# A change to a kernel

A Trainium2 kernel in Tile for eight cores. Each change is traced through the code before it is run; then its result is given, and at the end why.

## The inputs

From the reference program:

~~~python
D_MODEL = 1024
BATCH = 1
SEQ = 2048
DEPTH = 1
CHUNK = 64
HEAD_DIM = 64
ROPE_THETA = 10000.0
EPS = 1e-6
NEG = -1e30
MIX_W = D_MODEL
SWA_WIDTH = MIX_W // 2
SWA_Q_HEADS = SWA_WIDTH // HEAD_DIM
SWA_KV_HEADS = 2
SWA_GROUP = SWA_Q_HEADS // SWA_KV_HEADS
SWA_WINDOW = 128
SWA_WIN_CHUNKS = SWA_WINDOW // CHUNK
DIFF_WIDTH = MIX_W - SWA_WIDTH
DIFF_V_DIM = 2 * HEAD_DIM
DIFF_HEADS = DIFF_WIDTH // DIFF_V_DIM
Q_BLOCK = 128
D_FF = -(-8 * D_MODEL // (3 * 256)) * 256
IN_WIDTHS = [SWA_Q_HEADS * HEAD_DIM, SWA_KV_HEADS * HEAD_DIM, SWA_KV_HEADS * HEAD_DIM,
             DIFF_HEADS * 2 * HEAD_DIM, DIFF_HEADS * 2 * HEAD_DIM, DIFF_HEADS * DIFF_V_DIM]
IN_W = sum(IN_WIDTHS)
IN_SPLITS = [int(v) for v in np.cumsum(IN_WIDTHS)[:-1]]
kernel_name = "hybrid_swa_sink_diff_attn_block"
_drawn_inputs = setup_float32
def setup_float32(seed: int = 0) -> dict:
    key = jax.random.key(0)
    ks = jax.random.split(key, 16)
    nrm = lambda k, shape, scale: jax.random.normal(k, shape, dtype=jnp.float32) * scale
    gain = lambda k, shape: 1.0 + 0.02 * jax.random.normal(k, shape, dtype=jnp.float32)
    return {
        "x": nrm(ks[0], (BATCH, SEQ, D_MODEL), 1.0),
        "w_in": nrm(ks[1], (DEPTH, D_MODEL, IN_W), D_MODEL ** -0.5),
        "swa_sinks": nrm(ks[2], (DEPTH, SWA_Q_HEADS), 1.0),
        "diff_lambda_q1": nrm(ks[3], (DEPTH, HEAD_DIM), 0.1),
        "diff_lambda_k1": nrm(ks[4], (DEPTH, HEAD_DIM), 0.1),
        "diff_lambda_q2": nrm(ks[5], (DEPTH, HEAD_DIM), 0.1),
        "diff_lambda_k2": nrm(ks[6], (DEPTH, HEAD_DIM), 0.1),
        "diff_subln": gain(ks[7], (DEPTH, DIFF_V_DIM)),
        "w_out": nrm(ks[8], (DEPTH, MIX_W, D_MODEL), MIX_W ** -0.5),
        "norm_mix_pre": gain(ks[9], (DEPTH, D_MODEL)),
        "norm_mix_post": gain(ks[10], (DEPTH, D_MODEL)),
        "norm_ffn_pre": gain(ks[11], (DEPTH, D_MODEL)),
        "norm_ffn_post": gain(ks[12], (DEPTH, D_MODEL)),
        "w_gate": nrm(ks[13], (DEPTH, D_MODEL, D_FF), D_MODEL ** -0.5),
        "w_up": nrm(ks[14], (DEPTH, D_MODEL, D_FF), D_MODEL ** -0.5),
        "w_down": nrm(ks[15], (DEPTH, D_FF, D_MODEL), D_FF ** -0.5),
    }
def setup_float32(seed=0):
    import zlib
    import numpy as np
    out = dict(_drawn_inputs(seed))
    spreads = {}
    factors = {'swa_sinks': 8.0,
     'diff_lambda_q2': 8.0,
     'diff_subln': 3.296,
     'norm_mix_post': 3.53,
     'norm_ffn_pre': 3.402,
     'norm_ffn_post': 5.009}
    for name, (base, spread) in spreads.items():
        noise = np.random.default_rng([zlib.crc32(name.encode()), seed]).standard_normal(out[name].shape)
        drawn = base * np.exp(spread * noise) if base else spread * noise
        out[name] = __import__('jax').numpy.asarray(drawn.astype(out[name].dtype))
    for name, factor in factors.items():
        out[name] = (out[name] * factor).astype(out[name].dtype)
    return out
def setup_inputs():
    return {k: jnp.asarray(v).astype(jnp.bfloat16) for k, v in setup_float32(0).items()}
~~~

## The kernel

This version passes the check below.

~~~python
import math
from contextlib import ExitStack
import numpy as np
import ml_dtypes
import concourse.bass as bass
from concourse import mybir
from concourse.libnrt import PhysicalAddress, get_dma_mask_from_physical, logical_to_physical_core_id
BF = mybir.dt.bfloat16
F32 = mybir.dt.float32
I32 = mybir.dt.int32
AF = mybir.ActivationFunctionType
OP = mybir.AluOpType
AX = mybir.AxisListType
PSUM = bass.MemoryType.PSUM
GROUPS = [list(range(8))]
D = 1024
DFF = 2816
EPS = 1e-6
NEG = -30000.0
BIG = -1.0e30
LOW, HIGH = 1.0e-26, 1.0e26
SCALE = 0.125
LAMBDA_INIT = 0.2
def input_shard_spec():
    return {}
def _tables():
    inv = (1.0 / (10000.0 ** (np.arange(0, 64, 2, dtype=np.float32) / 64))).astype(np.float32)
    ang = np.arange(2048, dtype=np.float32)[:, None] * inv[None, :]
    cos, sin = np.cos(ang), np.sin(ang)
    cosd = np.concatenate([cos, cos, cos, cos], axis=1).T
    sind = np.concatenate([sin, sin, sin, sin], axis=1).T
    rope = np.zeros((8, 128, 2, 4, 64), np.float32)
    mask = np.zeros((8, 128, 2), np.float32)
    for c in range(8):
        for i in range(4):
            own = (8 * i + c) * 64
            rope[c, :, 0, i] = cosd[:, own:own + 64]
            rope[c, :, 1, i] = sind[:, own:own + 64]
        mask[c, :, 0] = np.where(np.arange(128) // 16 <= c, 1.0, 0.0)
        if c == 0:
            mask[c, :64, 1] = NEG
    ident = np.eye(128, dtype=np.float32)
    perm = np.zeros((128, 128), np.float32)
    for b in (0, 64):
        for d in range(32):
            perm[b + d + 32, b + d] = -1.0
            perm[b + d, b + d + 32] = 1.0
    edge = np.zeros((8, 128, 68), np.float32)
    for c in range(8):
        for tq in range(2):
            e = edge[c, :, 32 * tq:32 * tq + 32].reshape(128, 4, 8)
            e[:64, 2 * tq, c + 1:] = BIG
            e[:64, 2 * tq + 1:] = BIG
            e[64:, 2 * tq + 1, c + 1:] = BIG
            e[64:, 2 * tq + 2:] = BIG
    edge[0, :, 64] = BIG
    const = np.stack([ident, perm], axis=1)
    bf = ml_dtypes.bfloat16
    return rope.reshape(8, 128, 512).astype(bf), mask, const.astype(bf), edge
def kernel(tc, ins, outs):
    nc = tc.nc
    out = outs[0][0]
    x = ins["x"][0]
    w_in = ins["w_in"][0].rearrange("(k p) n -> p k n", p=128)
    w_out = ins["w_out"][0]
    w_gate = ins["w_gate"][0].rearrange("(k p) n -> p k n", p=128)
    w_up = ins["w_up"][0].rearrange("(k p) n -> p k n", p=128)
    w_down = ins["w_down"][0].rearrange("(f p) n -> p f n", p=128)
    rope_np, mask_np, const_np, edge_np = _tables()
    rope_d = nc.inline_tensor(rope_np, name="rope_tab")
    mask_d = nc.inline_tensor(mask_np, name="mask_tab")
    edge_d = nc.inline_tensor(edge_np, name="edge_tab")
    const_d = nc.inline_tensor(const_np, name="const_tab")
    pid_act = nc.scalar.partition_id()
    pid_pl = nc.gpsimd.partition_id()
    with ExitStack() as st:
        pool = lambda name, bufs=1, **kw: st.enter_context(tc.tile_pool(name=name, bufs=bufs, **kw))
        per = pool("per")
        wpool = pool("w")
        slots = [wpool.tile([128, 4096], BF, name=f"w{n}") for n in range(11)]
        turn_w = [0]
        psx = pool("psx", 2, space=PSUM)
        psy = pool("psy", 2, space=PSUM)
        psb = pool("psb", 2, space=PSUM)
        small = pool("small", 4)
        turn = [0]
        def bank(name="ps", which=None):
            if which is None:
                turn[0] ^= 1
                which = turn[0]
            return (psx if which == 0 else psy).tile([128, 512], F32, tag="xy"[which], name=name)
        def wtile(shape):
            size = int(np.prod(shape[1:]))
            names = "abcd"[:len(shape) - 1]
            flat = slots[turn_w[0] % len(slots)][:, 0:size]
            turn_w[0] += 1
            return flat.rearrange(f"p ({' '.join(names)}) -> p {' '.join(names)}",
                                  **dict(zip(names, shape[1:])))
        const = per.tile([128, 2, 128], BF, name="const")
        ident, perm = const[:, 0, :], const[:, 1, :]
        x_own = per.tile([128, 2, D], BF, name="x_own")
        kall = per.tile([128, 8, 1024], BF, name="kall")
        vall = per.tile([128, 8, 2 * 516], BF, name="vall")
        mask = per.tile([128, 2], F32, name="mask")
        gains = per.tile([128, 17], F32, name="gains")
        gpost = per.tile([128, 2, D], BF, name="gpost")
        lam = per.tile([128, 2], F32, name="lam")
        esink = per.tile([128, 4], F32, name="esink")
        sums = per.tile([128, 32], F32, name="sums")
        odT = per.tile([128, 4, 256], BF, name="odT")
        oaT = per.tile([128, 4, 256], BF, name="oaT")
        pnr = pool("pnr", 1)
        st_p1 = ExitStack()
        atp = pool("atp")
        p1 = st_p1.enter_context(tc.tile_pool(name="p1", bufs=1))
        p1r = st_p1.enter_context(tc.tile_pool(name="p1r", bufs=3))
        rope = p1.tile([128, 2, 4, 64], BF, name="rope")
        raw_g = p1.tile([8, 128], BF, name="raw_g")
        raw_g2 = p1.tile([9, 128], BF, name="raw_g2")
        w_kd = wtile([128, 8, 512])
        nc.sync.dma_start(out=w_kd[:, :, 0:256], in_=w_in[:, :, 1280:1536])
        pid_sp = nc.sync.partition_id()
        for t in range(2):
            for i2 in range(2):
                eng, pid = ((nc.sync, pid_sp), (nc.scalar, pid_act))[i2]
                eng.dma_start(
                    out=x_own[64 * i2:64 * i2 + 64, t, :],
                    in_=x[bass.ds(pid * 64 + (2 * t + i2) * 512, 64), :])
        nc.gpsimd.dma_start(out=const[:], in_=const_d[:, :, :])
        nc.gpsimd.dma_start(out=raw_g[0:8, :], in_=ins["norm_mix_pre"][0].rearrange("(k p) -> k p", p=128))
        nc.gpsimd.dma_start(out=raw_g2[0:8, :], in_=ins["norm_ffn_pre"][0].rearrange("(k p) -> k p", p=128))
        nc.gpsimd.dma_start(out=raw_g2[8:9, :], in_=ins["diff_subln"][0:1, :])
        nc.gpsimd.dma_start(out=mask[:], in_=mask_d[bass.ds(pid_pl, 1), :, :].rearrange("o p n -> (o p) n"))
        def load_w(tile_ap, src):
            return nc.sync.dma_start(out=tile_ap, in_=src)
        load_w(w_kd[:, :, 256:512], w_in[:, :, 1536:1792])
        nc.sync.dma_start(out=rope[:].rearrange("p a i r -> p (a i r)"),
                          in_=rope_d[bass.ds(pid_sp, 1), :, :].rearrange("o p n -> (o p) n"))
        w_vd = wtile([128, 8, 512])
        for b in range(2):
            load_w(w_vd[:, 4 * b:4 * b + 4], w_in[:, 4 * b:4 * b + 4, 1792:2304])
        w_kva = wtile([128, 8, 256])
        load_w(w_kva[:], w_in[:, :, 512:768])
        w_qd = wtile([128, 8, 512])
        for b in range(2):
            load_w(w_qd[:, :, b * 256:b * 256 + 256], w_in[:, :, 768 + b * 256:1024 + b * 256])
        w_qa = wtile([128, 8, 512])
        load_w(w_qa[:], w_in[:, :, 0:512])
        lamv = p1.tile([128, 4, 64], BF, name="lamv")
        sink = p1.tile([128, 8], BF, name="sink")
        load_w(sink[:], ins["swa_sinks"][0:1, :].to_broadcast([128, 8]))
        for n, key in enumerate(["diff_lambda_q1", "diff_lambda_k1", "diff_lambda_q2", "diff_lambda_k2"]):
            load_w(lamv[:, n, :], ins[key][0:1, :].to_broadcast([128, 64]))
        kloc = atp.tile([128, 16, 4, 16], BF, name="kloc")
        vloc = atp.tile([128, 2, 4, 129], BF, name="vloc")
        qbd = atp.tile([128, 4, 2, 256], BF, name="qbd")
        qabd = atp.tile([128, 2, 4, 256], BF, name="qabd")
        kvx = atp.tile([128, 2, 4, 2, 64], BF, name="kvx")
        hT = atp.tile([128, 8, 256], BF, name="hT")
        kva_loc = hT[:, 0:2, :]
        x1 = atp.tile([128, 2, D], F32, name="x1")
        kva_all = x1[:].rearrange("p a n -> p (a n)").bitcast(BF).rearrange("p (r m) -> p r m", r=8)
        kax = kvx[:, 0]
        va = atp.tile([128, 4, 2, 65], BF, name="va")
        ptw = [atp.tile([128, 2, 4, 128], BF, name=f"ptw{n}") for n in range(3)]
        ptd = [atp.tile([128, 4, 4, 128], BF, name=f"ptd{n}") for n in range(2)]
        ones = atp.tile([128, 128], F32, name="ones")
        wz = p1.tile([128, 512], BF, name="wz")
        nc.vector.memset(wz[:], 0.0)
        nc.vector.memset(ones[:], 1.0)
        nc.vector.memset(vloc[:, :, :, 128:129], 1.0)
        nc.vector.memset(va[:, :, :, 64:65], 1.0)
        nc.vector.memset(qbd[:], 0.0)
        nc.vector.memset(qabd[:], 0.0)
        mhalf = atp.tile([128, 2], F32, name="mhalf")
        nc.vector.memset(mhalf[:], -0.5)
        def rstd_of(ss, n, plus=None):
            w = ss.shape[1]
            ms = small.tile([128, w], F32, tag="ms", name="ms")
            if plus is None:
                nc.vector.tensor_scalar(out=ms[:], in0=ss, scalar1=1.0 / n, scalar2=EPS, op0=OP.mult, op1=OP.add)
            else:
                tc.keep_in_program_order(nc.vector.scalar_tensor_tensor(
                    out=ms[:], in0=ss, scalar=1.0 / n, in1=plus, op0=OP.mult, op1=OP.add))
            y = small.tile([128, w], F32, tag="rs", name="rs")
            nc.gpsimd.tensor_tensor(out=y[:], in0=ms[:], in1=mhalf[:, 0:w], op=OP.pow)
            return y
        def rstd_halves(ss):
            part = small.tile([128, 1], F32, tag="part", name="part")
            nc.vector.tensor_scalar(out=part[:], in0=ss[:, 0:1], scalar1=1.0 / D, scalar2=EPS, op0=OP.mult, op1=OP.add)
            return rstd_of(ss[:, 1:2], D, plus=part[:])
        warm = psb.tile([128, 1024], F32, tag="b", name="warm")
        for n in range(8):
            nc.tensor.matmul(warm[:, 0:512], lhsT=wz[:, 0:128], rhs=wz[:], start=True, stop=True)
        def load_gains(raw, lo, n):
            gps_bf = bank("gps")[:].bitcast(BF)
            nc.tensor.transpose(gps_bf[:, 0:n], raw[:], ident[0:n, 0:n])
            nc.vector.tensor_copy(gains[:, lo:lo + n], gps_bf[:, 0:n])
        load_gains(raw_g, 0, 8)
        xo = p1.tile([128, 8, 256], BF, name="xo")
        scale_b = p1.tile([128, 256], F32, name="scale_b")
        rs_rows = {}
        sq_rows = {}
        def row_sq(xt, key, t):
            if t == 0:
                sq_rows[key] = small.tile([128, 2], F32, tag="ssx", name="ssx")
            junk = p1.tile([128, D], BF, tag="junk", name="junk")
            tc.keep_in_program_order(
                nc.scalar.activation(junk[:], xt[:, t, :], AF.Square, accum_out=sq_rows[key][:, t:t + 1]))
        def row_scale(xt, key):
            ss = sq_rows[key]
            r = rstd_of(ss[:], D)
            keep = p1.tile([128, 2], F32, name=f"keep{key}")
            nc.vector.tensor_copy(keep[:], r[:])
            dg = p1.tile([128, 2, 128], F32, name=f"diag{key}")
            for t in range(2):
                nc.vector.tensor_scalar(out=dg[:, t, :], in0=ident, scalar1=keep[:, t:t + 1], scalar2=None, op0=OP.mult)
            rs_rows[key] = keep
            return dg
        def scale_rope(dg):
            rb = bank("rb")
            for t in range(2):
                nc.tensor.matmul(rb[:, t * 128:(t + 1) * 128], lhsT=ones[:], rhs=dg[:, t, :], start=True, stop=True)
            nc.vector.tensor_tensor(
                out=rope[:], in0=rope[:],
                in1=rb[:, 0:256].rearrange("p (i r) -> p i r", i=4).unsqueeze(1).to_broadcast([128, 2, 4, 64]), op=OP.mult)
            nc.scalar.copy(scale_b[:], rb[:, 0:256])
        def transpose_x(xt, t):
            tp = bank("tp")
            tpb = tp[:].bitcast(BF).rearrange("p (k n) -> p k n", k=8)
            for k in range(8):
                nc.tensor.transpose(tpb[:, k, :], xt[:, t, k * 128:(k + 1) * 128], ident)
            return tpb
        KS = 6
        for t in range(2):
            tpb = transpose_x(x_own, t)
            nc.vector.tensor_tensor(
                out=xo[:, 0:KS, t * 128:(t + 1) * 128], in0=tpb[:, 0:KS],
                in1=gains[:, 0:KS].unsqueeze(2).to_broadcast([128, KS, 128]), op=OP.mult)
            if t == 0:
                row_sq(x_own, "o", 0)
            for k in range(KS, 8):
                tc.keep_in_program_order(
                    nc.scalar.activation(xo[:, k, t * 128:(t + 1) * 128], tpb[:, k], AF.Copy, scale=gains[:, k:k + 1]))
        row_sq(x_own, "o", 1)
        dg_own = row_scale(x_own, "o")
        for tl in ptd:
            tc.keep_in_program_order(nc.gpsimd.memset(tl[:, :, :, 0:64], 0.0))
        cos2 = rope[:, 0].unsqueeze(1).to_broadcast([128, 2, 4, 64])
        sin2 = rope[:, 1].unsqueeze(1).to_broadcast([128, 2, 4, 64])
        def rope_start(ps):
            w = ps.shape[1]
            qb = p1r.tile([128, 512], BF, tag="qb", name="qb")[:, 0:w]
            nc.scalar.copy(qb, ps)
            return qb
        def rope_end(qb, cosv, sinv, dims, write):
            w = qb.shape[1]
            rot = bank("rot")[:, 0:w]
            nc.tensor.matmul(rot, lhsT=perm, rhs=qb, start=True, stop=True)
            t1 = p1r.tile([128, 512], BF, tag="t1", name="t1")[:, 0:w]
            t2 = p1r.tile([128, 512], BF, tag="t2", name="t2")[:, 0:w]
            v = lambda ap: ap.rearrange(dims[0], **dims[1])
            nc.vector.tensor_tensor(out=v(t1), in0=v(qb), in1=cosv, op=OP.mult)
            nc.vector.tensor_tensor(out=v(t2), in0=v(rot), in1=sinv, op=OP.mult)
            write(t1, t2)
        own_dims = ("p (b i r) -> p b i r", dict(b=2, i=4))
        def proj_T(w, b):
            ps = bank("pq")
            for j in range(2):
                h = 2 * b + j
                for k in range(8):
                    nc.tensor.matmul(ps[:, j * 256:(j + 1) * 256], lhsT=w[:, k, h * 128:(h + 1) * 128],
                                     rhs=xo[:, k, :], start=(k == 0), stop=(k == 7))
            return rope_start(ps[:])
        def wr_kd(b):
            def wr(t1, t2):
                nc.vector.tensor_tensor(out=kloc[:, :, 2 * b:2 * b + 2, :].rearrange("p j h t -> p h t j"),
                                        in0=t1.rearrange("p (h t j) -> p h t j", h=2, t=16),
                                        in1=t2.rearrange("p (h t j) -> p h t j", h=2, t=16), op=OP.add)
            return wr
        def wr_q(dst, b):
            def wr(t1, t2):
                for e in range(2):
                    sl = slice(64 * e, 64 * e + 64)
                    nc.vector.tensor_tensor(out=dst(b, e),
                                            in0=t1[sl, :].rearrange("p (a n) -> p a n", a=2),
                                            in1=t2[sl, :].rearrange("p (a n) -> p a n", a=2), op=OP.add)
            return wr
        dst_qa = lambda b, e: qabd[64 * b:64 * b + 64, b, e::2, :]
        dst_qd = lambda b, e: qbd[64 * e:64 * e + 64, 2 * b:2 * b + 2, e, :]
        with tc.collective(replica_groups=GROUPS, shared_outs=[kall[:], vall[:], kva_all], sems=3) as cc:
            q0 = proj_T(w_kd, 0)
            scale_rope(dg_own)
            q1 = proj_T(w_kd, 1)
            rope_end(q0, cos2, sin2, own_dims, wr_kd(0))
            pv = [bank("pv", t) for t in range(2)]
            def project_v(b):
                for t in range(2):
                    for k in range(4 * b, 4 * b + 4):
                        nc.tensor.matmul(pv[t][:], lhsT=xo[:, k, t * 128:(t + 1) * 128], rhs=w_vd[:, k, :],
                                         start=(k == 0), stop=(k == 7))
            project_v(0)
            rope_end(q1, cos2, sin2, own_dims, wr_kd(1))
            project_v(1)
            inc = cc.remote_dma_broadcast_einops(
                kall[:], kloc[:].rearrange("p j h t -> p (j h t)"), remote_sem=cc.sems[0],
                repeat="R p m -> S p R m")
            for t in range(2):
                ps = pv[t]
                nc.scalar.activation(vloc[:, t, :, 0:128], ps[:].rearrange("p (h d) -> p h d", h=4), AF.Copy,
                                     scale=rs_rows["o"][:, t:t + 1])
            cc.remote_dma_broadcast_einops(
                vall[:], vloc[:].rearrange("p t h d -> p (t h d)"), remote_sem=cc.sems[1],
                repeat="R (x r) m -> S (R r) x m", sizes={"r": 16})
            ps = bank("pka")
            for s in range(2):
                for k in range(8):
                    nc.tensor.matmul(ps[:, s * 256:s * 256 + 256], lhsT=w_kva[:, k, s * 128:s * 128 + 128],
                                     rhs=xo[:, k, :], start=(k == 0), stop=(k == 7))
            kq = rope_start(ps[:, 0:256])
            nc.vector.tensor_tensor(out=kva_loc[:, 1, :], in0=ps[:, 256:512], in1=scale_b[:], op=OP.mult)
            q0 = proj_T(w_qd, 0)
            def wr_ka(t1, t2):
                nc.vector.tensor_tensor(out=kva_loc[:, 0, :], in0=t1, in1=t2, op=OP.add)
            rope_end(kq, rope[:, 0], rope[:, 1], ("p (i r) -> p i r", dict(i=4)), wr_ka)
            cc.remote_dma_broadcast_einops(
                kva_all, kva_loc.rearrange("p s n -> p (s n)"), remote_sem=cc.sems[2], repeat="R p m -> S p R m")
            sent = cc.last_trigger
            cc.wait_inc(cc.sems[0], inc, acquire=[kall[:]])
            cc.wait_inc(cc.sems[1], inc, acquire=[vall[:]])
            cc.wait_inc(cc.sems[2], inc, acquire=[kva_all])
        kview = kall[:].rearrange("p r (j n) -> p (r j) n", j=16)
        count = {"d": 0, "w": 0}
        def unit_scores(tq, hp, i, qs):
            diag = i == 2 * tq + 1
            w = 64 if diag else 128
            lo = tq * 128 + 128 - w
            sps = psb.tile([128, 1024], F32, tag="b", name="sps")
            for a, q in enumerate(qs):
                for hh in range(2):
                    h = 2 * hp + hh
                    o = (a * 2 + hh) * 2 * w
                    nc.tensor.matmul(sps[:, o:o + 2 * w], lhsT=kview[:, :, h * 16 + i * 4 + q],
                                     rhs=qbd[:, h, :, lo:lo + w], start=True, stop=True)
            if diag:
                pt = ptd[count["d"] % 2]
                count["d"] += 1
                view = pt[:, :, :, 64:128]
                masked = view
            else:
                pt = ptw[count["w"] % 3]
                count["w"] += 1
                view = pt[:]
                masked = pt[:, :, :, 0:64] if i == 2 * tq else None
            nc.scalar.activation(view, sps[:].rearrange("p (a b n) -> p a b n", b=4, n=w), AF.Exp, scale=SCALE)
            if masked is not None:
                nc.vector.tensor_scalar(out=masked, in0=masked, scalar1=3.0e38, scalar2=mask[:, 0:1],
                                        op0=OP.min, op1=OP.mult)
            return pt
        units = []
        for tq in range(2):
            for hp in range(2):
                us = [(tq, hp, i, (2 * z, 2 * z + 1)) for i in range(2 * tq + 1) for z in range(2)]
                us.append((tq, hp, 2 * tq + 1, (0, 1, 2, 3)))
                units += [(u, n == 0, n == len(us) - 1) for n, u in enumerate(us)]
        q1 = proj_T(w_qd, 1)
        rope_end(q0, cos2, sin2, own_dims, wr_q(dst_qd, 0))
        a0 = proj_T(w_qa, 0)
        rope_end(q1, cos2, sin2, own_dims, wr_q(dst_qd, 1))
        ahead = [unit_scores(*units[0][0])]
        a1 = proj_T(w_qa, 1)
        ahead.append(unit_scores(*units[1][0]))
        load_gains(raw_g2, 8, 9)
        nc.vector.tensor_scalar(out=gains[:, 16:17], in0=gains[:, 16:17], scalar1=1.0 - LAMBDA_INIT,
                                scalar2=None, op0=OP.mult)
        rope_end(a0, cos2, sin2, own_dims, wr_q(dst_qa, 0))
        rope_end(a1, cos2, sin2, own_dims, wr_q(dst_qa, 1))
        nc.gpsimd.tensor_copy(kvx[:, :, :, 1, :], kva_loc.rearrange("p s (i r) -> p s i r", i=4))
        halo = nc.s_assert_within(((pid_pl + 7) % 8) * 512 + ((pid_pl + 7) // 8) * 64 - 64, 0, 3584)
        nc.gpsimd.tensor_copy(
            kvx[:, :, :, 0, :],
            kva_all.rearrange("p n m -> p (n m)")[:, bass.ds(halo, 512)].rearrange("p (s i r) -> p s i r", s=2, i=4))
        lprod = p1.tile([128, 2, 64], F32, name="lprod")
        es = p1.tile([128, 2, 2, 2], F32, name="es")
        nc.scalar.activation(es[:].rearrange("p a b c -> p (a b c)"), sink[:], AF.Exp)
        for j2 in range(2):
            sl = slice(64 * j2, 64 * j2 + 64)
            nc.vector.tensor_copy(esink[sl, :].rearrange("p (j e) -> p j e", j=2),
                                  es[sl, :, :, j2].rearrange("p e j -> p j e"))
        pta = [atp.tile([128, 2, 512], BF, name=f"pta{n}") for n in range(2)]
        def swa_scores(n):
            sps = psb.tile([128, 2, 512], F32, tag="b", name="sps")
            for i2 in range(2):
                nc.tensor.matmul(sps[:, i2, :], lhsT=kax[:, 2 * n + i2].rearrange("p b r -> p (b r)"),
                                 rhs=qabd[:].rearrange("p e j (i r) -> p i (e j) r", i=4)[:, 2 * n + i2],
                                 start=True, stop=True)
            if n == 0:
                nc.scalar.activation(pta[n][:, 0, :], sps[:, 0, :], AF.Exp, scale=SCALE, bias=mask[:, 1:2])
                nc.scalar.activation(pta[n][:, 1, :], sps[:, 1, :], AF.Exp, scale=SCALE)
            else:
                nc.scalar.activation(pta[n][:], sps[:], AF.Exp, scale=SCALE)
        def swa_load_v():
            tp = bank("tpv", 0)
            tpb = tp[:].bitcast(BF)
            for i in range(4):
                nc.tensor.transpose(tpb[:, i * 128:(i + 1) * 128], kvx[:, 1, i].rearrange("p b r -> p (b r)"), ident)
            nc.vector.tensor_copy(va[:, :, :, 0:64], tpb[:, 0:512].rearrange("p (i u d) -> p i u d", i=4, u=2))
        lv = lamv[:].rearrange("p (a b) n -> p a b n", b=2)
        nc.vector.tensor_tensor(out=lprod[:], in0=lv[:, :, 0, :], in1=lv[:, :, 1, :], op=OP.mult)
        lsum = p1.tile([128, 2], F32, name="lsum")
        nc.vector.tensor_reduce(out=lsum[:], in_=lprod[:], axis=AX.X, op=OP.add)
        nc.scalar.activation(lsum[:], lsum[:], AF.Exp)
        nc.vector.tensor_tensor(out=lam[:, 0:1], in0=lsum[:, 0:1], in1=lsum[:, 1:2], op=OP.subtract)
        nc.vector.tensor_scalar(out=lam[:, 1:2], in0=lam[:, 0:1], scalar1=-1.0, scalar2=-LAMBDA_INIT,
                                op0=OP.mult, op1=OP.add)
        st_p1.close()
        def after_send(ld):
            tc.add_manual_dep(ld.ins, sent.ins.name,
                              mybir.DependencyInfo(mybir.DependencyClass.Sync, mybir.DependencyReason.DATA),
                              reason="send first")
        for n, key in enumerate(["norm_mix_post", "norm_ffn_post"]):
            after_send(load_w(gpost[:, n, :], ins[key][0:1, :].to_broadcast([128, D])))
        wo_b = wtile([128, 4, 1024])
        after_send(load_w(wo_b[:], w_out[512:1024, :].rearrange("(h p) n -> p h n", p=128)))
        wo_a = wtile([128, 4, 1024])
        for e in range(2):
            after_send(load_w(wo_a[64 * e:64 * e + 64], w_out[256 * e:256 * e + 256, :].rearrange("(j d) n -> d j n", d=64)))
        wgu = []
        def load_gu(f):
            wt = wtile([128, 2, 8, 256])
            for n, w in enumerate((w_gate, w_up)):
                ld = load_w(wt[:, n], w[:, :, f * 256:(f + 1) * 256])
                if f < 9:
                    after_send(ld)
            wgu.append(wt)
        for f in range(9):
            load_gu(f)
        p2 = pool("p2", reuse_waits="tile")
        p2r = pool("p2r", 2, reuse_waits="tile")
        def unit_values(tq, hp, i, qs, pt, acc, first, last):
            for a, q in enumerate(qs):
                for hh in range(2):
                    for m in range(2):
                        nc.tensor.matmul(acc[hh][:, m, 0:129], lhsT=pt[:, a, 2 * hh + m, :],
                                         rhs=vall[:, (i % 2) * 4 + q, :].rearrange(
                                             "p (t h d) -> p t h d", t=2, h=4)[:, i // 2, 2 * hp + hh, :],
                                         start=(first and a == 0 and m == 0), stop=(last and a == len(qs) - 1),
                                         skip_group_check=True)
        def finish_heads(hp, tq, acc):
            od = p2r.tile([128, 2, 128], F32, tag="od", name="od")
            r = small.tile([128, 2, 2], F32, tag="rl", name="rl")
            l = sums[:, 8 * tq + 4 * hp:8 * tq + 4 * hp + 4]
            for hh in range(2):
                nc.vector.tensor_copy(l[:, 2 * hh:2 * hh + 2], acc[hh][:, :, 128])
            nc.vector.reciprocal(r[:].rearrange("p h m -> p (h m)"), l)
            nc.vector.tensor_tensor(out=r[:, :, 1], in0=r[:, :, 1], in1=lam[:, 1:2].to_broadcast([128, 2]), op=OP.mult)
            for hh in range(2):
                a = acc[hh]
                t1 = p2.tile([128, 128], F32, tag="ot", name="ot")
                nc.vector.tensor_scalar(out=t1[:], in0=a[:, 0, 0:128], scalar1=r[:, hh, 0:1], scalar2=None, op0=OP.mult)
                nc.vector.scalar_tensor_tensor(out=od[:, hh, :], in0=a[:, 1, 0:128], scalar=r[:, hh, 1:2], in1=t1[:],
                                               op0=OP.mult, op1=OP.add)
            sq = p2.tile([128, 2, 128], F32, tag="oj", name="oj")
            nc.vector.tensor_tensor(out=sq[:], in0=od[:], in1=od[:], op=OP.mult)
            ss = small.tile([128, 2], F32, tag="ss2", name="ss2")
            nc.vector.tensor_reduce(out=ss[:], in_=sq[:], axis=AX.X, op=OP.add)
            rr = rstd_of(ss[:], 128)
            ob = p2r.tile([128, 2, 128], BF, tag="ob", name="ob")
            for hh in range(2):
                nc.vector.tensor_scalar(out=ob[:, hh, :], in0=od[:, hh, :], scalar1=rr[:, hh:hh + 1], scalar2=None,
                                        op0=OP.mult)
            def evac():
                tp = bank("tpo", 1 - tq)
                tpb = tp[:].bitcast(BF)
                for hh in range(2):
                    nc.tensor.transpose(tpb[:, hh * 128:(hh + 1) * 128], ob[:, hh, :], ident)
                nc.vector.tensor_scalar(
                    out=odT[:, 2 * hp:2 * hp + 2, tq * 128:(tq + 1) * 128],
                    in0=tpb[:, 0:256].rearrange("p (h n) -> p h n", h=2),
                    scalar1=gains[:, 16:17], scalar2=None, op0=OP.mult)
            evac.ob = ob
            return evac
        oa = p2.tile([128, 4, 2, 2, 64], BF, name="oa")
        def swa_finish(i, ov, es, l):
            nc.vector.tensor_tensor(out=l.rearrange("p (j e) -> p j e", j=2), in0=ov[:, :, :, 64],
                                    in1=es[:].rearrange("p (j e) -> p j e", j=2), op=OP.add)
            rl = small.tile([128, 4], F32, tag="la", name="la")
            nc.vector.reciprocal(rl[:], l)
            nc.vector.tensor_tensor(out=oa[:, i], in0=ov[:, :, :, 0:64],
                                    in1=rl[:].rearrange("p (j e) -> p j e", j=2).unsqueeze(3).to_broadcast([128, 2, 2, 64]),
                                    op=OP.mult)
        def swa_transpose(which=1):
            tp = bank("tpa", which)
            tpb = tp[:].bitcast(BF).rearrange("p (i j n) -> p i j n", i=4, j=2)
            for i in range(4):
                for jp in range(2):
                    nc.tensor.transpose(tpb[:, i, jp, :], oa[:, i, jp].rearrange("p e d -> p (e d)"), ident)
            for jp in range(2):
                nc.vector.tensor_copy(
                    oaT[:, 2 * jp:2 * jp + 2, :].rearrange("p j (i r) -> p j i r", i=4),
                    tpb[:, :, jp, :].rearrange("p i (j r) -> p j i r", j=2))
        def swa_values(i):
            ops = bank("ops", 0)
            ov = ops[:, 0:260].rearrange("p (j e d) -> p j e d", j=2, e=2)
            pt = pta[i // 2][:, i % 2, :].rearrange("p (e j r) -> p e j r", e=2, j=4)
            for jp in range(2):
                for e in range(2):
                    nc.tensor.matmul(ov[:, jp, e, :], lhsT=pt[:, e, 2 * jp:2 * jp + 2, :].rearrange("p j r -> p (j r)"),
                                     rhs=va[:, i, e, :], start=(jp == 0 and e == 0), stop=True,
                                     skip_group_check=True)
            swa_finish(i, ov, esink, sums[:, 16 + 4 * i:20 + 4 * i])
        def norm_tail(sts, g, res, dst, after=None, cut=512):
            ss = small.tile([128, 2], F32, tag="ssn", name="ssn")
            tmp = pnr.tile([128, D], F32, tag="tmpn", name="tmpn")
            junk = pnr.tile([128, 512], BF, tag="junkn", name="junkn")
            for n, ps in enumerate(sts):
                nc.scalar.activation(junk[:], ps, AF.Square, accum_out=ss[:, n:n + 1])
                if n == 1:
                    r = rstd_halves(ss)
                tc.keep_in_program_order(nc.vector.tensor_tensor(
                    out=tmp[:, n * 512:(n + 1) * 512], in0=ps, in1=g[:, n * 512:(n + 1) * 512], op=OP.mult))
            for n, sl in enumerate((slice(0, cut), slice(cut, D))):
                nc.vector.scalar_tensor_tensor(out=dst[:, sl], in0=tmp[:, sl], scalar=r[:], in1=res[:, sl],
                                               op0=OP.mult, op1=OP.add)
                if after:
                    after(n)
        def mix_mm(tq, which=None):
            sts = []
            for n in range(2):
                ps = bank("mix", 1 - tq if which is None else which)
                for k in range(8):
                    lt = (oaT if k < 4 else odT)[:, k % 4, tq * 128:(tq + 1) * 128]
                    rt = (wo_a if k < 4 else wo_b)[:, k % 4, n * 512:(n + 1) * 512]
                    nc.tensor.matmul(ps[:], lhsT=lt, rhs=rt, start=(k == 0), stop=(k == 7))
                sts.append(ps[:])
            return sts
        def mix_norm(tq, sts):
            ss = small.tile([128, 2], F32, tag="ssh", name="ssh")
            junk = pnr.tile([128, 512], BF, tag="junkn", name="junkn")
            def sq(n):
                nc.scalar.activation(junk[:], x1[:, tq, n * 512:(n + 1) * 512], AF.Square, accum_out=ss[:, n:n + 1])
            norm_tail(sts, gpost[:, 0, :], x_own[:, tq, :], x1[:, tq, :], after=sq)
            r = rstd_halves(ss)
            hs = kloc[:].rearrange("p j h t -> p (j h t)")
            nc.vector.tensor_scalar(out=hs, in0=x1[:, tq, :], scalar1=r[:], scalar2=None, op0=OP.mult)
            return hs
        def h_transpose(tq, hs):
            tp = bank("tph", 0)
            tpb = tp[:].bitcast(BF).rearrange("p (k n) -> p k n", k=8)
            for k in range(8):
                nc.tensor.transpose(tpb[:, k, :], hs[:, k * 128:(k + 1) * 128], ident)
            nc.vector.tensor_tensor(out=hT[:, :, tq * 128:(tq + 1) * 128], in0=tpb,
                                    in1=gains[:, 8:16].unsqueeze(2).to_broadcast([128, 8, 128]), op=OP.mult)
        state = {}
        for n, (u, fst, lst) in enumerate(units):
            tq, hp = u[0], u[1]
            if n + 2 < len(units):
                ahead.append(unit_scores(*units[n + 2][0]))
            if fst:
                acc = [bank(f"acc{hh}", hp)[:].rearrange("p (m d) -> p m d", m=2) for hh in range(2)]
            unit_values(*u, ahead.pop(0), acc, fst, lst)
            if lst:
                state[tq, hp] = finish_heads(hp, tq, acc)
            if (tq, hp) == (0, 1):
                z = n - 3
                if z < 2:
                    swa_scores(z)
                if z == 0:
                    swa_load_v()
                else:
                    swa_values(2 * z - 2)
                    swa_values(2 * z - 1)
            if (tq, hp) == (1, 0) and u[2:] == (0, (0, 1)):
                swa_transpose()
            if (tq, hp) == (1, 0) and u[2:] == (0, (2, 3)):
                state[0, 0]()
                state[0, 1]()
            if (tq, hp) == (1, 0) and u[2:] == (1, (0, 1)):
                sts0 = mix_mm(0)
                hs0 = mix_norm(0, sts0)
            if (tq, hp) == (1, 1) and u[2:] == (2, (0, 1)):
                state[1, 0]()
        h_transpose(0, hs0)
        p3 = pool("p3", reuse_waits="tile")
        p3r = pool("p3r", 2, reuse_waits="tile")
        actT = p3.tile([128, 22, 256], BF, name="actT")
        def gate_up(f, lo, hi, middle=None):
            w = hi - lo
            ps = psb.tile([128, 2, 2, 256], F32, tag="b", name="gu")
            for s in range(2):
                if middle and s == 1:
                    middle()
                for n in range(2):
                    for k in range(8):
                        nc.tensor.matmul(ps[:, s, n, 0:w], lhsT=wgu[f][:, n, k, s * 128:(s + 1) * 128],
                                         rhs=hT[:, k, lo:hi], start=(k == 0), stop=(k == 7))
            gate_act(f, lo, hi, ps)
        def gate_act(f, lo, hi, ps):
            w = hi - lo
            sg = p3r.tile([128, 2, 256], F32, tag="sg", name="sg")
            nc.scalar.activation(sg[:, :, 0:w], ps[:, :, 0, 0:w], AF.Silu)
            nc.vector.tensor_tensor(out=actT[:, 2 * f:2 * f + 2, lo:hi], in0=sg[:, :, 0:w], in1=ps[:, :, 1, 0:w], op=OP.mult)
        EARLY = 6
        okt = small.tile([128, 32], F32, tag="okt", name="okt")
        nc.vector.tensor_scalar(out=okt[:], in0=sums[:], scalar1=LOW, scalar2=None, op0=OP.is_ge)
        nc.vector.scalar_tensor_tensor(out=okt[:], in0=sums[:], scalar=HIGH, in1=okt[:], op0=OP.is_le, op1=OP.mult)
        ok1 = small.tile([128, 1], F32, tag="ok1", name="ok1")
        nc.vector.tensor_reduce(out=ok1[:], in_=okt[:], axis=AX.X, op=OP.min)
        flag = small.tile([1, 1], I32, tag="flag", name="flag")
        def count():
            cnt = bank("cnt", 1)
            nc.tensor.matmul(cnt[0:1, 0:1], lhsT=ok1[:], rhs=ones[:, 0:1], start=True, stop=True)
            nc.vector.tensor_scalar(out=flag[:], in0=cnt[0:1, 0:1], scalar1=127.5, scalar2=None, op0=OP.is_lt)
        gate_up(0, 0, 128, middle=count)
        bad = nc.values_load(flag[0:1, 0:1], min_val=0, max_val=1)
        def dyn(ap):
            return ap.rearrange("p o n -> p (o n)")
        def safe_swa():
            qt, pn, pT = ptw[0][:, 0, 0, :], ptw[0][:, 0, 1, :], ptw[0][:, 0, 2, :]
            with tc.For_i(0, 4) as i:
                with tc.For_i(0, 2) as e:
                    for jp in range(2):
                        nc.vector.tensor_copy(qt.rearrange("p (j r) -> p j r", j=2),
                                              qabd[:].rearrange("p e j n -> p (e j) n")
                                              [:, bass.ds(4 * e + 2 * jp, 2), bass.ds(64 * i, 64)])
                        sc = psb.tile([128, 1024], F32, tag="b", name="sas")
                        nc.tensor.matmul(sc[:, 0:128], lhsT=qt,
                                         rhs=dyn(kax.rearrange("p i b r -> p i (b r)")[:, bass.ds(i, 1), :]),
                                         start=True, stop=True)
                        nc.vector.tensor_scalar(out=sc[:, 0:64], in0=sc[:, 0:64], scalar1=edges[:, bass.ds(64 + i, 1)],
                                                scalar2=None, op0=OP.add)
                        mx = small.tile([128, 4], F32, tag="mx", name="mx")
                        rs = rsink[:, bass.ds(e + 2 * jp, 1)]
                        nc.vector.tensor_reduce(out=mx[:, 0:1], in_=sc[:, 0:128], axis=AX.X, op=OP.max)
                        nc.vector.scalar_tensor_tensor(out=mx[:, 0:1], in0=mx[:, 0:1], scalar=SCALE, in1=rs,
                                                       op0=OP.mult, op1=OP.max)
                        nc.vector.tensor_scalar(out=mx[:, 1:2], in0=mx[:, 0:1], scalar1=-1.0, scalar2=None, op0=OP.mult)
                        nc.scalar.activation(pn, sc[:, 0:128], AF.Exp, scale=SCALE, bias=mx[:, 1:2])
                        nc.scalar.activation(mx[:, 2:3], rs, AF.Exp, bias=mx[:, 1:2])
                        tp = psb.tile([128, 1024], F32, tag="b", name="tps")
                        tpb = tp[:].bitcast(BF)
                        nc.tensor.transpose(tpb[:, 0:128], pn, ident)
                        nc.vector.tensor_copy(pT, tpb[:, 0:128])
                        ov = bank("opss", 0)
                        nc.tensor.matmul(ov[:, 0:65], lhsT=pT,
                                         rhs=va[:].rearrange("p i e d -> p (i e d)")[:, bass.ds(130 * i + 65 * e, 65)],
                                         start=True, stop=True)
                        nc.vector.tensor_tensor(out=mx[:, 3:4], in0=ov[:, 64:65], in1=mx[:, 2:3], op=OP.add)
                        nc.vector.reciprocal(mx[:, 3:4], mx[:, 3:4])
                        nc.vector.tensor_scalar(
                            out=oa[:].rearrange("p i j e d -> p (i j e d)")[:, bass.ds(256 * i + 64 * e + 128 * jp, 64)],
                            in0=ov[:, 0:64], scalar1=mx[:, 3:4], scalar2=None, op0=OP.mult)
            swa_transpose(0)
        def safe_diff():
            pn, pT = ptw[0][:, 0], ptw[1][:, 0]
            om = p2.tile([128, 2, 128], F32, tag="oj", name="oj")
            buf = x1[:].rearrange("p a n -> p (a n)")
            zero = ptw[1][:, 1, 0, :]
            nc.vector.memset(zero, 0.0)
            with tc.For_i(0, 4) as h:
                with tc.For_i(0, 2) as tq:
                    with tc.For_i(0, 2) as m:
                        sc = [psb.tile([128, 1024], F32, tag="b", name="scs") for _ in range(2)]
                        mx = small.tile([128, 4], F32, tag="mx", name="mx")
                        for i in range(4):
                            nc.tensor.matmul(
                                sc[i // 2][:, (i % 2) * 512:(i % 2) * 512 + 512],
                                lhsT=qbd[:].rearrange("p h m n -> p (h m n)")[:, bass.ds(512 * h + 256 * m + 128 * tq, 128)],
                                rhs=kall[:].rearrange("p r (j n) -> p (r j) n", j=16)[:, :, bass.ds(16 * h + 4 * i, 4)],
                                start=True, stop=True)
                        for z in range(2):
                            edge = sc[z][:].rearrange("p (i r n) -> p (i r) n", i=2, r=8)
                            nc.vector.tensor_tensor(
                                out=buf[:, 1024 * z:1024 * z + 1024].rearrange("p (i n) -> p i n", n=64), in0=edge,
                                in1=edges[:, bass.ds(32 * tq + 16 * z, 16)].unsqueeze(2).to_broadcast([128, 16, 64]),
                                op=OP.add)
                            nc.vector.tensor_reduce(out=mx[:, z:z + 1], in_=buf[:, 1024 * z:1024 * z + 1024], axis=AX.X, op=OP.max)
                        nc.vector.tensor_tensor(out=mx[:, 0:1], in0=mx[:, 0:1], in1=mx[:, 1:2], op=OP.max)
                        nc.vector.tensor_scalar(out=mx[:, 0:1], in0=mx[:, 0:1], scalar1=-SCALE, scalar2=None, op0=OP.mult)
                        acc = bank("accs", 0)
                        nc.tensor.matmul(acc[:, 0:129], lhsT=zero, rhs=const[:].rearrange("p a b -> p (a b)")[:, 0:129],
                                         start=True, stop=False, skip_group_check=True)
                        with tc.For_i(0, 2) as z:
                            for y in range(2):
                                nc.scalar.activation(
                                    pn.rearrange("p q k -> p k q"),
                                    buf[:, bass.ds(1024 * z + 512 * y, 512)].rearrange("p (k q) -> p k q", q=4),
                                    AF.Exp, scale=SCALE, bias=mx[:, 0:1])
                                tp = psb.tile([128, 1024], F32, tag="b", name="tps")
                                tpb = tp[:].bitcast(BF)
                                for q in range(4):
                                    nc.tensor.transpose(tpb[:, q * 128:(q + 1) * 128], pn[:, q, :], ident)
                                nc.vector.tensor_copy(pT.rearrange("p q k -> p (q k)"), tpb[:, 0:512])
                                for q in range(4):
                                    nc.tensor.matmul(acc[:, 0:129], lhsT=pT[:, q, :],
                                                     rhs=vall[:, 4 * y + q, :][:, bass.ds(516 * z + 129 * h, 129)],
                                                     start=False, stop=True, skip_group_check=True)
                        nc.vector.reciprocal(mx[:, 2:3], acc[:, 128:129])
                        nc.vector.tensor_scalar(out=om[:].rearrange("p m d -> p (m d)")[:, bass.ds(128 * m, 128)],
                                                in0=acc[:, 0:128], scalar1=mx[:, 2:3], scalar2=None, op0=OP.mult)
                    nc.vector.scalar_tensor_tensor(out=om[:, 0, :], in0=om[:, 1, :], scalar=lam[:, 1:2], in1=om[:, 0, :],
                                                   op0=OP.mult, op1=OP.add)
                    nc.vector.tensor_tensor(out=om[:, 1, :], in0=om[:, 0, :], in1=om[:, 0, :], op=OP.mult)
                    ss = small.tile([128, 1], F32, tag="sssafe", name="sssafe")
                    nc.vector.tensor_reduce(out=ss[:], in_=om[:, 1, :], axis=AX.X, op=OP.add)
                    rr = rstd_of(ss[:], 128)
                    nc.vector.tensor_scalar(out=pn[:, 0, :], in0=om[:, 0, :], scalar1=rr[:, 0:1], scalar2=None, op0=OP.mult)
                    tp = psb.tile([128, 1024], F32, tag="b", name="tpf")
                    tpb = tp[:].bitcast(BF)
                    nc.tensor.transpose(tpb[:, 0:128], pn[:, 0, :], ident)
                    nc.vector.tensor_scalar(out=odT[:].rearrange("p h n -> p (h n)")[:, bass.ds(256 * h + 128 * tq, 128)],
                                            in0=tpb[:, 0:128], scalar1=gains[:, 16:17], scalar2=None, op0=OP.mult)
        edges = p3.tile([128, 68], F32, name="edges")
        rsink = p3.tile([128, 4], F32, name="rsink")
        sink2 = p3.tile([128, 8], BF, name="sink2")
        def load_rest():
            load_gu(9)
            load_gu(10)
        def load_down(wd):
            f = len(wd)
            nf = 4 if f < 5 else 2
            wt = wtile([128, nf, 1024])
            load_w(wt[:], w_down[:, 4 * f:4 * f + nf, :])
            wd.append(wt)
        def down(tq, sts, wd):
            for n in range(2):
                for f in range(22):
                    nc.tensor.matmul(sts[n], lhsT=actT[:, f, tq * 128:(tq + 1) * 128],
                                     rhs=wd[f // 4][:, f % 4, n * 512:(n + 1) * 512], start=(f == 0), stop=(f == 21))
        obs = [ptw[tq][:].rearrange("p a b n -> p (a b n)") for tq in range(2)]
        dn1 = [bank("dn1", 1)[:] for n in range(2)]
        def finish_down(wd):
            dn0 = [bank("dn0", 0)[:] for n in range(2)]
            down(0, dn0, wd)
            norm_tail(dn0, gpost[:, 1, :], x1[:, 0, :], obs[0])
            down(1, dn1, wd)
        EARLY = 6
        kept = turn_w[0]
        with tc.If(bad == 0, preferred_fallthrough_block=True) as choice:
            gate_up(1, 0, 128)
            state[1, 1]()
            hs1 = mix_norm(1, mix_mm(1))
            load_rest()
            for f in range(2, EARLY):
                if f == EARLY - 1:
                    h_transpose(1, hs1)
                gate_up(f, 0, 128)
            wd = []
            for f in range(11):
                gate_up(f, 128 if f < EARLY else 0, 256)
                if f < 6:
                    load_down(wd)
            finish_down(wd)
        del wgu[9:]
        turn_w[0] = kept
        with choice.Else():
            nc.gpsimd.dma_start(out=edges[:], in_=edge_d[bass.ds(pid_pl, 1), :, :].rearrange("o p n -> (o p) n"))
            nc.gpsimd.dma_start(out=sink2[:], in_=ins["swa_sinks"][0:1, :].to_broadcast([128, 8]))
            for j2 in range(2):
                sl = slice(64 * j2, 64 * j2 + 64)
                nc.vector.tensor_copy(rsink[sl, :].rearrange("p (j e) -> p j e", j=2),
                                      sink2[sl, :].rearrange("p (e j z) -> p e j z", e=2, j=2)[:, :, :, j2]
                                      .rearrange("p e j -> p j e"))
            safe_swa()
            safe_diff()
            for tq in range(2):
                h_transpose(tq, mix_norm(tq, mix_mm(tq, 0)))
            load_rest()
            wd = []
            for f in range(11):
                gate_up(f, 0, 256)
                if f < 6:
                    load_down(wd)
            finish_down(wd)
        def to_rank0(cc, pieces):
            for arm in tc.SwitchCoreId([mybir.EngineType.Pool]):
                rank = arm.logical % 8
                if rank == 0:
                    cc.wait_entry_barrier(synchronizes=[])
                phys = logical_to_physical_core_id(arm.logical - rank, arm.node_id_4)
                dst = PhysicalAddress.from_phys(phys, node_id=arm.node_id_4)
                for sem, recv, src in pieces:
                    if rank == 0:
                        cc.wait_inc(cc.sems[sem], 80, acquire=[recv[:, 1:8]])
                    else:
                        cc.remote_dma(recv[:, rank], src, remote_sem=cc.sems[sem], pid=dst.pnc, routing_id=dst.rid,
                                      dma_engine_mask=get_dma_mask_from_physical(int(arm) % 128, phys))
        CUT = 512
        halves = [slice(0, CUT), slice(CUT, D)]
        ov = out.rearrange("(i n r) d -> i r n d", n=8, r=64)
        with tc.collective(replica_groups=GROUPS, shared_outs=[kall[:], vall[:]], sems=3) as cc:
            for tq in range(2):
                ob = obs[tq]
                if tq == 0:
                    to_rank0(cc, [(0, kall[:], ob)])
                else:
                    norm_tail(dn1, gpost[:, 1, :], x1[:, tq, :], ob, cut=CUT)
                    to_rank0(cc, [(1 + n, vall[:, :, cs], ob[:, cs]) for n, cs in enumerate(halves)])
                cols = [slice(0, 1024)] if tq == 0 else halves
                for m, cs in enumerate(cols):
                    whole = kall if tq == 0 else vall
                    for i2 in range(2):
                        nc.scalar.dma_start(out=ov[2 * tq + i2, :, 0, cs], in_=ob[64 * i2:64 * i2 + 64, cs])
                    for i2 in range(2):
                        nc.sync.dma_start(out=ov[2 * tq + i2, :, 1:8, cs], in_=whole[64 * i2:64 * i2 + 64, 1:8, cs])
~~~

## The check

Each version is built for the chip and then run in the instruction-level simulator with its race detector on. The run must end, and the outputs must be finite and agree with the reference within bounds. A version can fail by a data race, a semaphore race, a deadlock, NaN or inf, wrong values, a read of memory that it has not written, or a refusal by the build. The simulator fills memory that was never written with NaN and refuses most reads of bytes that still belong to an earlier tile. Tile gives a tile its slot at its first write; tiles of one tag take their slots in the order in which the code first writes them, while other ready work may be reordered; a deadlock over slots is found when the kernel is built.

## Change 1, to the kernel above

~~~diff
--- before.py
+++ after.py
@@ -340,8 +340,10 @@
                 for hh in range(2):
                     h = 2 * hp + hh
                     o = (a * 2 + hh) * 2 * w
-                    nc.tensor.matmul(sps[:, o:o + 2 * w], lhsT=kview[:, :, h * 16 + i * 4 + q],
-                                     rhs=qbd[:, h, :, lo:lo + w], start=True, stop=True)
+                    for m in range(2):
+                        sl = slice(64 * m, 64 * m + 64)
+                        nc.tensor.matmul(sps[:, o + w * m:o + w * m + w], lhsT=kview[sl, :, h * 16 + i * 4 + q],
+                                         rhs=qbd[sl, h, m, lo:lo + w], start=True, stop=True)
             if diag:
                 pt = ptd[count["d"] % 2]
                 count["d"] += 1
~~~

### Trace

1. The diff has one hunk, in `unit_scores`. One full-height matmul per (a, hh), `sps[:, o:o + 2 * w]` from `kview[:, :, ...]` and `qbd[:, h, :, lo:lo + w]`, becomes two matmuls for m = 0, 1. Each contracts over `sl = slice(64 * m, 64 * m + 64)` and writes `sps[:, o + w * m:o + w * m + w]`. Touched: the `psb` tile under tag "b" (4 KiB per partition, two banks), `kall` through `kview`, and `qbd`. No semaphore, tag or slot changes.

2. Are the values still the same? `dst_qd` writes `qbd[64 * e:64 * e + 64, 2 * b:2 * b + 2, e, :]`, and `nc.vector.memset(qbd[:], 0.0)` clears the rest. So for third index m only rows 64m..64m+63 are nonzero. The old contraction over 128 rows added zeros from the other half. The new one drops those zeros and keeps the same 64 products, so the arithmetic is preserved.

3. Do the shapes agree? `kview` is [128, 128, 64], so `kview[sl, :, h * 16 + i * 4 + q]` is [64, 128] with a column step of 64 elements. The moving operand `qbd[sl, h, m, lo:lo + w]` is [64, w]. The output is [128, w]. The largest column index is 3·16 + 3·4 + 3 = 63, inside 64. Both operands start at partition 0 or both at 64, which are legal row-tile starts. No refusal follows from this.

4. Is all of `sps` written before the Exp? In the first unit (tq = 0, hp = 0, i = 0, qs = (0, 1)), w = 128 and lo = 0. The offsets o are 0, 256, 512, 768, and m adds 0 or 128, so eight writes cover columns 0–1023. In a diagonal unit (i = 1 for tq = 0, i = 3 for tq = 1), w = 64 and qs has four entries. Here o = (2a + hh)·128 runs 0 to 896, and sixteen writes of 64 cover 0–1023. The layout (b, n) with b = 2hh + m matches `unit_values`' `pt[:, a, 2 * hh + m, :]`. Nothing is left unwritten.

5. Does `start=True` on each half destroy its neighbour? The flag clears the bits of the 2 KiB bank, not its data. Each piece is one matmul with no later accumulation, so this closes on the absence of a second matmul per piece.

6. Which banks do the halves hit? A bank is 512 fp32. At w = 128: o = 0 gives m = 0 in columns 0–127 and m = 1 in 128–255, both in the tile's first bank. o = 256 gives 256–383 and 384–511, again the first bank. o = 512 and 768 use the second bank in the same way. At w = 64 each bank receives eight matmuls, alternating between rows 0–63 and 64–127. All outputs span partitions 0–127, hence all four quadrants.

7. Does anything order an m = 0 write against the m = 1 write after it? They occupy different row groups of the array: rows 0–63 and rows 64–127. The Trainium skill, in its TensorE page, says matmuls on different row groups run concurrently, starting about 4 ns apart; that they start and end in program order does not keep their output streams apart. Its PSUM page says different row tiles may not access one bank at the same time, that software must synchronise them, and that a clash in one bank × quadrant raises `PSUM_COLLISION`, disjoint columns or not.

8. Could the framework's dependency tracking supply that wait? Two TensorE instructions in one bank get queue order only, and this is stated to suffice except across row tiles, where each row tile needs its own PSUM tile. Here both row tiles share one `sps` tile and one bank. The added lines put no wait between them, and no other engine's instruction touches `sps` until the Exp. The suspicion stands.

9. When is it first met? `ahead = [unit_scores(*units[0][0])]` issues m = 0 to columns 0–127, then m = 1 to 128–255 of one bank. The m = 1 LDWEIGHTS goes to other rows and may be pulled ahead, so the two matmuls can overlap. Every later unit repeats the pattern.

10. Are the readers still covered? The Exp reads the tile after all TensorE writes to it. `kall` is acquired by `cc.wait_inc(cc.sems[0], inc, acquire=[kall[:]])`, and each half reads a subset of the rows read before. No further fault appears.

11. Weighing: values, shapes and coverage hold. The one fault is the unordered pair of row-tile writes into one bank and the same quadrants, met already in the first score unit. The remaining doubt is whether the check models row-tile concurrency. The forecast is a PSUM bank conflict between two matmuls.

Verdict before the run: it fails with a data race (chance of passing: 19 in 100).

### Result

The version failed with a data race.

~~~text
concourse.bass_interp.WorkerRaceCondition: Worker process crashed during simulation: 1 (exit code 1), 2 (exit code 1), 3 (exit code 1), 4 (exit code 1), 8 (exit code 1)
Worker 1 raised bass_rust.PsumBankConflict: PSUM bank conflict (core 0): PE WRITE(sps_444) and the earlier PE WRITE(sps_444) both use PSUM bank 6, partitions 0-31, and nothing orders them: the earlier instruction is PE instruction #326 and engine PE is only synchronized with PE instructions through #318. PSUM collision: two Tensor Engine matmuls from different row tiles (stationary operands at SBUF partitions 0 and 64, tiling mode 64x128) write the same PSUM bank quadrant (partitions 0-127 and 0-127) without ordering. The PE array runs different row tiles of one tiling mode concurrently; on tr [cut]
Prior Instruction I-445 :  PE Matmult out=[dt.float32@sps_444_set:[[1024, 128], [1, 128]]] in=[dt.bfloat16@qbd_183_set:[[2048, 64], [1, 128]], dt.bfloat16@kall_129_set:[[8192, 64], [64, 128]]] start_tensor_calc=True stop_tensor_calc=True tile_size=(64, 128) tile_position=(0, 0) ldweights=False  layer=timed_kernel
Current Instruction I-446 :  PE Matmult out=[dt.float32@sps_444_set+128:[[1024, 128], [1, 128]]] in=[dt.bfloat16@qbd_183_set+131328:[[2048, 64], [1, 128]], dt.bfloat16@kall_129_set+524288:[[8192, 64], [64, 128]]] start_tensor_calc=True stop_tensor_calc=True tile_size=(64, 128) tile_position=(64, 0) ldweights=False  layer=timed_kernel
Prior Instruction Traceback:
File "kernel.py", line 372, in kernel
ahead = [unit_scores(*units[0][0])]
File "kernel.py", line 345, in unit_scores
nc.tensor.matmul(sps[:, o + w * m:o + w * m + w], lhsT=kview[sl, :, h * 16 + i * 4 + q],
~~~

## Trying a fix

Steps 6 to 9 found this: I-445 (stationary rows from 0, columns 0–127) and I-446 (rows from 64, columns 128–255) write bank 6 of `sps_444` unordered. A repair must give each row tile its own bank; making m the outer column index uses the two banks already held.

~~~diff
--- before.py
+++ after.py
@@ -340,8 +340,8 @@
                 for hh in range(2):
                     h = 2 * hp + hh
-                    o = (a * 2 + hh) * 2 * w
                     for m in range(2):
                         sl = slice(64 * m, 64 * m + 64)
-                        nc.tensor.matmul(sps[:, o + w * m:o + w * m + w], lhsT=kview[sl, :, h * 16 + i * 4 + q],
+                        o = (2 * len(qs) * m + 2 * a + hh) * w
+                        nc.tensor.matmul(sps[:, o:o + w], lhsT=kview[sl, :, h * 16 + i * 4 + q],
                                          rhs=qbd[sl, h, m, lo:lo + w], start=True, stop=True)
             if diag:
@@ -444,5 +444,6 @@
                 for hh in range(2):
                     for m in range(2):
-                        nc.tensor.matmul(acc[hh][:, m, 0:129], lhsT=pt[:, a, 2 * hh + m, :],
+                        s = 2 * len(qs) * m + 2 * a + hh
+                        nc.tensor.matmul(acc[hh][:, m, 0:129], lhsT=pt[:, s // 4, s % 4, :],
                                          rhs=vall[:, (i % 2) * 4 + q, :].rearrange(
                                              "p (t h d) -> p t h d", t=2, h=4)[:, i // 2, 2 * hp + hh, :],
~~~

With two q's, m = 1 starts at column 4·128 = 512; with four, at 8·64 = 512. Each bank therefore sees one row tile, and slot reuse still waits for the Exp. The Exp keeps its order, and `unit_values` picks piece s by the same formula; the masks treat all pieces alike. No space is added. The remaining risk is a conflict between tiling modes, such as with `warm`, which looks small. Chance of passing: 90 in 100.

The patched version passed the check.

The pass confirms that the check no longer finds the bank conflict and that the outputs agree with the reference; the patched version was not run on a chip. The patch cures the fault: each unit keeps one row tile per bank, with no wait added. Separate banks were not the only possible repair, as the text before the run has it: an order between the two writes would also meet the rule. The split stays whole, and the two row tiles may still overlap, now in different banks. The score and value hunks were tested only together.

## Why change 1 failed

The rule is that of the Trainium skill's PSUM page: different row tiles of one tiling mode may not write one bank × quadrant at the same time, disjoint columns or not, and software must order them. Queue order alone does not. Before the change one full-height matmul wrote both halves of each (a, hh), so no second row tile existed.

A chip would be harmed (not run): the PSUM page reports, as measured, error 1004 for such writes at four or more fp32 columns per matmul, and these write 128 or 64.

The trace in hindsight. The forecast was right. Steps 6 and 7 decided it: both halves of a pair lie in one bank, and their row groups may run at once. Step 9 named the pair that was caught, in the first `unit_scores` call.

The result settles step 11's doubt, "whether the check models row-tile concurrency": it does.

Step 5 closed on "the absence of a second matmul per piece"; that count agrees with the code. The patched version passed with the same split, so the check found no second fault in it behind the first.

To carry over. When a matmul is split over contraction rows, so that its stationary operands start at different SBUF partitions, work out the PSUM bank and quadrants of each piece: row tiles of one tiling mode that nothing orders must not write the same bank × quadrant, even when their columns are disjoint. Separate banks keep them apart.
